# A change to a kernel

A Trainium2 kernel in Tile. Each change is traced through the code before it is run; then its result is given, and at the end why.

## The inputs

From the reference program:

~~~python
D_MODEL = 1024
BATCH = 1
SEQ = 512
DEPTH = 2
N_MIXERS = 2
SB_HEADS = 16
SB_HEAD_DIM = D_MODEL // SB_HEADS
Q_BLOCK = 128
HG_EXPAND = 128
HG_HEADS = D_MODEL // HG_EXPAND
HG_KEY_DIM = HG_EXPAND
HG_VAL_DIM = D_MODEL // HG_HEADS
HG_CHUNK = 64
D_FF = 4 * D_MODEL
N_SB = (DEPTH + N_MIXERS - 1) // N_MIXERS
N_HG = DEPTH // N_MIXERS
EPS = 1e-6
CHUNK = 64
CONV_K = 4
GLA_HEADS = 4
GLA_DK = 64
GLA_DV = 128
GLA_QK = GLA_HEADS * GLA_DK
GLA_WIDTH = GLA_HEADS * GLA_DV
GLA_GATE_RANK = 16
GLA_GATE_TEMP = 16.0
DIFF_HEADS = 4
DIFF_DH = 64
DIFF_DV = 2 * DIFF_DH
DIFF_QK = DIFF_HEADS * 2 * DIFF_DH
DIFF_WIDTH = DIFF_HEADS * DIFF_DV
MIX_WIDTH = GLA_WIDTH + DIFF_WIDTH
GLA_CONV_WIDTH = 2 * GLA_QK + GLA_WIDTH
SPLIT_SIZES = (GLA_QK, GLA_QK, GLA_WIDTH, GLA_GATE_RANK, GLA_WIDTH,
               DIFF_QK, DIFF_QK, DIFF_WIDTH, DIFF_WIDTH)
IN_WIDTH = 2 * GLA_QK + 2 * GLA_WIDTH + GLA_GATE_RANK + 2 * DIFF_QK + 2 * DIFF_WIDTH
_drawn_inputs = setup_inputs
def setup_inputs(seed=0):
    out = dict(first_inputs(seed))
    for name, value in second_inputs(seed + 1).items():
        if name != "x":
            out[name + "_2"] = value
    return out
def setup_inputs(seed=0):
    import zlib
    import numpy as np
    out = dict(_drawn_inputs(seed))
    spreads = {}
    factors = {'norm_gains': 2.988,
     'sb_q_gain': 8.0,
     'sb_k_gain': 8.0,
     'hg_norm_gain': 8.0,
     'b_ada_2': 3.701,
     'norm_g_2': 8.0,
     'w_gk_2': 3.286,
     'b_gk_2': 8.0,
     'gla_norm_g_2': 8.0,
     'qn_g_2': 8.0,
     'kn_g_2': 8.0,
     'lam_q1_2': 8.0,
     'lam_k1_2': 8.0,
     'lam_q2_2': 6.952,
     'lam_k2_2': 8.0,
     'diff_norm_g_2': 8.0}
    for name, (base, spread) in spreads.items():
        noise = np.random.default_rng([zlib.crc32(name.encode()), seed]).standard_normal(out[name].shape)
        drawn = base * np.exp(spread * noise) if base else spread * noise
        out[name] = __import__('jax').numpy.asarray(drawn.astype(out[name].dtype))
    for name, factor in factors.items():
        out[name] = (out[name] * factor).astype(out[name].dtype)
    return out
~~~

## The kernel

This version passes the check below. Parts that the changes do not touch are left out, as marked.

~~~python
import math
from contextlib import ExitStack
import concourse.bass as bass
import concourse.tile as tile
from concourse import mybir
from concourse._compat import with_exitstack
F32 = mybir.dt.float32
F32R = mybir.dt.float32r
BF16 = mybir.dt.bfloat16
U8 = mybir.dt.uint8
AF = mybir.ActivationFunctionType
ALU = mybir.AluOpType
AX = mybir.AxisListType
PSUM = bass.MemoryType.PSUM
T = 512
D = 1024
NK = 8
EPS = 1e-6
NEG = -1.0e30
UNIT = 2048
WBUFS = 3
LOOK = 2
SV_COLS = {}
def _sv_layout():
    pos = 0
    for name, n in (
        ("ng", 32), ("sbq", 1), ("sbk", 1), ("lbl", 8), ("hgn", 1), ("c", 8), ("bada", 48),
        ("ng2", 16), ("conv", 64), ("bgk", 4), ("glan", 2), ("qn", 2), ("kn", 2), ("lam", 8),
        ("dn", 2),
    ):
        SV_COLS[name] = pos
# ... lines 32 to 45 stand in the diff
        self.loaded = 0
        self.made = 0
    def load_to(self, u):
        while self.loaded <= min(u, self.n - 1):
            t = self.pool.tile([128, UNIT], F32, tag="raw", name="raw", bufs=2)
            self.nc.sync.dma_start(out=t, in_=self.blob[self.loaded])
            self.raw[self.loaded] = t
            self.loaded += 1
    def make_to(self, h):
        nc = self.nc
        while self.made <= min(h, 2 * self.n - 1):
            u, j = divmod(self.made, 2)
            self.load_to(u + 1)
            src = self.raw[u][:, j * 1024:(j + 1) * 1024]
# ... lines 60 to 87 stand in the diff
        return pp.tile(list(shape), F32, tag=tag, name=tag, bufs={"mm": 3, "z": 3, "tp": 1, "o": 1}[tag])
    S.preload_act_table_set("natural_log_exp_and_others")
    sv = cp.tile([128, SV_N], F32, name="sv")
    cst = cp.tile([128, 5, 128], F32, name="cst")
    msk = cp.tile([128, 6, 32], U8, name="msk")
    wgk = cp.tile([128, 128], F32, name="wgk")
# ... lines 94 to 96 left out
    xh = [cp.tile([128, T], F32R, name=f"xh{k}") for k in range(NK)]
    xl = [cp.tile([128, T], F32R, name=f"xl{k}") for k in range(NK)]
    mods = cp.tile([128, 2, 24], F32, name="mods")
    cact = cp.tile([128, 8], F32, name="cact")
    lbt = cp.tile([128, 4, 8], F32, name="lbt")
# ... lines 102 to 108 stand in the diff
        if k == 3:
            ws.load_to(0)
    nc.sync.dma_start(out=cst, in_=consts_d)
    mtmp = sp.tile([128, 6, 32], F32, tag="A", name="mtmp", bufs=BUFS["A"])
# ... lines 113 to 115 left out
    ident, ones, bones = cst[:, 0], cst[:, 1], cst[:, 2]
# ... lines 117 to 119 left out
    lam_init = [0.8 - 0.6 * math.exp(-0.3 * l) for l in range(2)]
    for i, val in enumerate((EPS, math.log(0.125), math.log(1.0 - lam_init[0]), math.log(1.0 - lam_init[1]))):
        G.memset(kc[:, i:i + 1], val)
    EPSC, LN8, LNI = kc[:, 0:1], kc[:, 1:2], (kc[:, 2:3], kc[:, 3:4])
    def col(name, i=0):
        return sv[:, SV_COLS[name] + i:SV_COLS[name] + i + 1]
    def act(out, in_, func, scale=1.0, bias=0.0, accum=None):
        kw = {"accum_out": accum} if accum is not None else {}
        S.activation(out=out, in_=in_, func=func, scale=scale, bias=bias, **kw)
    def tt(out, a, b, op):
        V.tensor_tensor(out=out, in0=a, in1=b, op=op)
    def stt(out, a, s, b, op0, op1):
        V.scalar_tensor_tensor(out=out, in0=a, scalar=s, in1=b, op0=op0, op1=op1)
    def sig_ls(src, n=T):
        a = sb("A", (128, n))
        act(a, src, AF.Abs)
        act(a, a, AF.Exp, scale=-1.0)
        act(a, a, AF.Ln, bias=1.0)
        ls = sb("S", (128, n))
        stt(ls, src, 0.0, a, ALU.min, ALU.subtract)
        return ls
# ... lines 141 to 170 stand in the diff
            sum_t[0] = sb("C")
            act(sum_t[0], x[0], AF.Square)
        else:
            a = sb("A")
# ... lines 175 to 182 stand in the diff
        rsqrt(Rt, p, D)
        if tok:
            p = ps("tp")
            for b in range(4):
                PE.transpose(p[:, b * 128:(b + 1) * 128], Rt[:, b * 128:(b + 1) * 128], ident)
            V.tensor_copy(rtok, p.rearrange("p (b c) -> p b c", c=128)[:, :, 0])
    def mm3(p, w, hs, ls_, j, first, last):
        wh, wl = w
        a, b = wh[:, j * 128:(j + 1) * 128], wl[:, j * 128:(j + 1) * 128]
# ... lines 192 to 207 stand in the diff
                for t in range(4):
                    th, tl = xh[k][:, t * 128:(t + 1) * 128], xl[k][:, t * 128:(t + 1) * 128]
                    PE.matmul(p[t], lhsT=th, rhs=a, start=k == 0, stop=False)
# ... lines 211 to 219 stand in the diff
    def width(unit):
        return sum((qb + 1) * 128 for qb, _ in unit)
    def scores(qn, kn, r, unit, mask):
        z = ps("z")
        for qb, off in unit:
# ... lines 225 to 229 left out
    def transp(w, wt, unit, on_act):
        p = ps("tp")
        for b in range(width(unit) // 128):
            PE.transpose(p[:, b * 128:(b + 1) * 128], w[:, b * 128:(b + 1) * 128], ident)
        for qb, off in unit:
            n = (qb + 1) * 128
            o = wt[:, qb * 512:qb * 512 + n]
            if on_act:
                S.copy(o, p[:, off:off + n])
            else:
                V.tensor_copy(o, p[:, off:off + n])
# ... lines 241 to 252 stand in the diff
                    V.tensor_scalar(out=vt[t][j], in0=p[t], scalar1=rtok[:, t:t + 1], scalar2=None, op0=ALU.mult)
# ... lines 254 to 262 stand in the diff
        PE.matmul(p, lhsT=bones, rhs=sq, start=True, stop=True)
        rs = sb("S")
        rsqrt(rs, p, 64, bias)
# ... lines 266 to 281 stand in the diff
            a = sb("A", (128, w))
            act(a, z, AF.Abs)
            act(a, a, AF.Exp, scale=-1.0)
            act(a, a, AF.Ln, bias=1.0)
            spl = sb("S", (128, w))
            stt(spl, z, 0.0, a, ALU.max, ALU.add)
            c = sb("C", (128, w))
            for qb, off in unit:
                n = (qb + 1) * 128
                hi = off + n - 1
                lo = off - 1 if off else None
                V.tensor_tensor_scan(out=c[:, hi:lo:-1], data0=ones[:, 0:1].to_broadcast([128, n]),
                                     data1=spl[:, hi:lo:-1], initial=0.0, op0=ALU.mult, op1=ALU.add)
# ... lines 295 to 311 stand in the diff
    def ada_part(l, j):
        acc = sb("s", (128, 1024))
        for kk in range(4):
            t = sp.tile([128, UNIT], F32, tag="raw", name="raw", bufs=2)
            nc.sync.dma_start(out=t, in_=ada[(l * 3 + j) * 4 + kk])
            for e in range(2):
                k = kk * 2 + e
                src = t[:, e * 1024:(e + 1) * 1024]
                if k == 0:
                    V.tensor_scalar(out=acc, in0=src, scalar1=cact[:, 0:1], scalar2=None, op0=ALU.mult)
                else:
                    stt(acc, src, cact[:, k:k + 1], acc, ALU.mult, ALU.add)
        p = ps("tp", (128, 8))
        for i in range(8):
# ... lines 326 to 371 stand in the diff
        ls = sig_ls(f)
        e = sb("A")
        act(e, f, AF.Exp, scale=-1.0)
        act(e, e, AF.Ln, scale=lb, bias=1.0)
        k = sb("Q")
        G.tensor_tensor(out=k, in0=ls, in1=f, op=ALU.subtract)
        act(k, k, AF.Exp)
# ... lines 379 to 462 stand in the diff
        p = ps("tp")
        PE.matmul(p, lhsT=ones, rhs=sq, start=True, stop=True)
        rs = sb("S")
        rsqrt(rs, p, 128, bias)
        stt(oc, oc, gain, rs, ALU.mult, ALU.mult)
# ... lines 468 to 488 stand in the diff
    gp = cp.tile([128, 2, 8], F32, name="gp")
# ... lines 490 to 522 stand in the diff
                for m in range(2):
                    z = scores(qn, kn, 64 * m, unit, cb[:, 2])
                    e = sb("Q", (128, w))
                    for qb, off in unit:
                        n = (qb + 1) * 128
                        i = qb * 2 + m
# ... lines 529 to 535 stand in the diff
                    i = qb * 2
                    V.reciprocal(out=st[:, 2, i:i + 2], in_=st[:, 1, i:i + 2])
                    tt(st[:, 2, i + 1:i + 2], st[:, 2, i + 1:i + 2], nlam, ALU.mult)
                    e0, e1 = es[0][:, off:off + n], es[1][:, off:off + n]
# ... lines 540 to 584 stand in the diff
            for j in range(3):
                s_ = 3 - j
                stt(u[:, s_:], p[:, 0:T - s_], sv[:, c0 + j:c0 + j + 1], u[:, s_:], ALU.mult, ALU.add)
            ls = sig_ls(u)
            act(ls, ls, AF.Exp)
            stt(u, ls, post, u, ALU.mult, ALU.mult)
            return u
        def to_tok(src, tag):
            p = ps("tp")
            for b in range(4):
                PE.transpose(p[:, b * 128:(b + 1) * 128], src[:, b * 128:(b + 1) * 128], ident)
# ... lines 596 to 708 stand in the diff
    def put(name, a):
        c = SV_COLS[name]
        sv[:a.shape[0], c:c + a.shape[1]] = a
# ... lines 712 to 714 left out
        return np.concatenate([a, a], axis=1).T
# ... lines 716 to 730 left out
    wgk = np.zeros((4, 32, 128), np.float32)
    wgk[:, :16] = f["w_gk_2"].reshape(2, 16, 2, 128).transpose(0, 2, 1, 3).reshape(4, 16, 128)
    wgk = wgk.reshape(128, 128)
    i = np.arange(128)
    consts = np.zeros((128, 5, 128), np.float32)
# ... lines 736 to 740 left out
    masks = np.zeros((128, 6, 32), np.float32)
    s, t = (i % 32)[:, None], np.arange(32)[None]
    masks[:, 0] = s == t
    for j, m in enumerate((1, 2, 4, 8, 16)):
# ... lines 745 to 760 stand in the diff
~~~

## The check

Each version is built for the chip and then run in the instruction-level simulator with its race detector on. The run must end, and the outputs must be finite and agree with the reference within bounds. A version can fail by a data race, a semaphore race, a deadlock, NaN or inf, wrong values, a read of memory that it has not written, or a refusal by the build. The simulator fills memory that was never written with NaN and refuses most reads of bytes that still belong to an earlier tile. Tile gives a tile its slot at its first write; tiles of one tag take their slots in the order in which the code first writes them, while other ready work may be reordered; a deadlock over slots is found when the kernel is built. The race detector takes semaphore waits and drains, with what follows from them, as order. Queue order serves between TensorE's matmuls and transposes, except in the row-tile case below; on another engine it does not order a compute instruction's write after an earlier compute instruction's read, whatever the distance. It also counts as data races, when nothing orders them, two engines on one PSUM bank and 32-partition quadrant, reads included; two matmuls from different row tiles of one tiling mode into one bank and quadrant; and two Pool instructions in which different Q7 cores both read or both write the same 16 partitions, the cores being counted from each operand's start partition. A wait on an engine's compute instruction covers its earlier compute instructions. Most reads of SBUF or PSUM bytes last written under another tensor's name are refused, padding included.

## Change 1, to the kernel above

~~~diff
--- before.py
+++ after.py
@@ -32,14 +32,12 @@
         pos += n
     return pos
 SV_N = _sv_layout()
-SEC_PAIRS = [
-    (1552, 2064), (1680, 2192), (1808, 2320), (1936, 2448),
-    (1024, 256), (384, 0), (128, 512), (640, 768), (896, 1040),
-    (1168, 1296), (1424, 3088), (3216, 3344), (3472, 3472),
-]
+N_UNITS = 137
 class Stream:
-    def __init__(self, nc, pool, blob, n_units):
-        self.nc, self.pool, self.blob, self.n = nc, pool, blob, n_units
+    def __init__(self, nc, pool, blob, order):
+        self.nc, self.pool, self.blob, self.n = nc, pool, blob, blob.shape[0]
+        self.order = order
+        self.on_pool = False
         self.raw = {}
         self.parts = {}
         self.pos = 0
@@ -60,28 +58,32 @@
             wh = self.pool.tile([128, 1024], F32R, tag="wh", name="wh", bufs=WBUFS)
             wl = self.pool.tile([128, 1024], F32R, tag="wl", name="wl", bufs=WBUFS)
             nc.scalar.copy(wh, src)
-            nc.vector.tensor_tensor(out=wl, in0=src, in1=wh.bitcast(F32), op=ALU.subtract)
+            eng = nc.gpsimd if self.on_pool else nc.vector
+            eng.tensor_tensor(out=wl, in0=src, in1=wh.bitcast(F32), op=ALU.subtract)
             self.parts[self.made] = (wh, wl)
             if j == 1:
                 del self.raw[u]
             self.made += 1
-    def next(self):
+    def next(self, spec):
+        self.order.append(spec)
         self.make_to(self.pos + LOOK)
         r = self.parts.pop(self.pos)
         self.pos += 1
         return r
-    def skip(self):
-        self.make_to(self.pos + LOOK)
-        self.parts.pop(self.pos)
-        self.pos += 1
+def merge(*lists):
+    items = []
+    for j, steps in enumerate(lists):
+        items += [((i + 0.5) / len(steps), j, i, f) for i, f in enumerate(steps)]
+    for _, _, _, f in sorted(items, key=lambda e: e[:3]):
+        f()
 @with_exitstack
-def block_kernel(ctx: ExitStack, tc, xt, blob, ada, sv_d, wgk_d, consts_d, masks_d, out):
+def block_kernel(ctx: ExitStack, tc, order, xt, blob, ada, sv_d, wgk_d, consts_d, masks_d, out):
     nc = tc.nc
     V, S, G, PE = nc.vector, nc.scalar, nc.gpsimd, nc.tensor
     cp = ctx.enter_context(tc.tile_pool(name="cp", bufs=1))
     sp = ctx.enter_context(tc.tile_pool(name="sp", bufs=1))
     pp = ctx.enter_context(tc.tile_pool(name="pp", bufs=1, space=PSUM))
-    BUFS = {"A": 3, "S": 4, "C": 4, "Q": 10, "v": 8, "s": 2, "D": 2, "st": 4}
+    BUFS = {"hh": 9, "hl": 9, "A": 3, "S": 3, "C": 3, "Q": 12, "v": 8, "s": 2, "D": 2, "st": 4}
     def sb(tag, shape=(128, T), dtype=F32):
         return sp.tile(list(shape), dtype, tag=tag, name=tag, bufs=BUFS[tag])
     def ps(tag, shape=(128, T)):
@@ -102,7 +104,7 @@
     Rt = cp.tile([128, T], F32, name="Rt")
     rtok = cp.tile([128, 4], F32, name="rtok")
     lamt = cp.tile([128, 2, 4], F32, name="lamt")
-    ws = Stream(nc, sp, blob, blob.shape[0])
+    ws = Stream(nc, sp, blob, order)
     nc.sync.dma_start(out=sv, in_=sv_d)
     for k in range(NK):
         nc.sync.dma_start(out=x[k], in_=xt[:, k, :])
@@ -141,30 +143,6 @@
     def rsqrt(out, in_, n, bias=0.0):
         act(out, in_, AF.Ln, scale=1.0 / n, bias=EPSC)
         act(out, out, AF.Exp, scale=-0.5, bias=bias)
-    def split(h, l, src):
-        S.copy(h, src)
-        tt(l, src, h.bitcast(F32), ALU.subtract)
-    ls = sig_ls(sv[:, SV_COLS["c"]:SV_COLS["c"] + 8], 8)
-    act(ls, ls, AF.Exp)
-    tt(cact, ls, sv[:, SV_COLS["c"]:SV_COLS["c"] + 8], ALU.mult)
-    lg = sv[:, SV_COLS["lbl"]:SV_COLS["lbl"] + 8]
-    tt(lbt[:, 0], lg, lg, ALU.max)
-    tt(lbt[:, 0], lg, lbt[:, 0], ALU.subtract)
-    act(lbt[:, 0], lbt[:, 0], AF.Exp)
-    V.reciprocal(out=lbt[:, 1], in_=lbt[:, 0])
-    tt(lbt[:, 0], lbt[:, 0], lbt[:, 1], ALU.mult)
-    tt(lbt[:, 2], lbt[:, 0], lbt[:, 0], ALU.subtract)
-    V.tensor_scalar(out=lbt[:, 3], in0=lbt[:, 2], scalar1=-1.0, scalar2=1.0, op0=ALU.mult, op1=ALU.add)
-    for l in range(2):
-        lp = sp.tile([64, 2], F32, tag="lp", name="lp", bufs=2)
-        c0 = SV_COLS["lam"] + 4 * l
-        for i in range(2):
-            tt(lp[:, i:i + 1], sv[0:64, c0 + 2 * i:c0 + 2 * i + 1], sv[0:64, c0 + 2 * i + 1:c0 + 2 * i + 2], ALU.mult)
-        p = ps("tp", (128, 2))
-        PE.matmul(p, lhsT=ones[0:64, :], rhs=lp, start=True, stop=True)
-        act(lamt[:, l, 0:2], p, AF.Exp)
-        tt(lamt[:, l, 2:3], lamt[:, l, 1:2], lamt[:, l, 0:1], ALU.subtract)
-        V.tensor_scalar(out=lamt[:, l, 3:4], in0=lamt[:, l, 2:3], scalar1=lam_init[l], scalar2=None, op0=ALU.subtract)
     sum_t = [None]
     def norm_chunk(k, gain=None):
         if k == 0:
@@ -175,8 +153,10 @@
             act(a, x[k], AF.Square)
             G.tensor_tensor(out=sum_t[0], in0=sum_t[0], in1=a, op=ALU.add)
         if gain is not None:
-            act(xh[k], x[k], AF.Copy, scale=gain)
-            stt(xl[k], x[k], gain, xh[k].bitcast(F32), ALU.mult, ALU.subtract)
+            norm_operand(k, gain)
+    def norm_operand(k, gain):
+        act(xh[k], x[k], AF.Copy, scale=gain)
+        stt(xl[k], x[k], gain, xh[k].bitcast(F32), ALU.mult, ALU.subtract)
     def norm_end(tok=False):
         p = ps("tp")
         PE.matmul(p, lhsT=ones, rhs=sum_t[0], start=True, stop=True)
@@ -192,16 +172,16 @@
         PE.matmul(p, lhsT=a, rhs=hs, start=first, stop=False)
         PE.matmul(p, lhsT=a, rhs=ls_, start=False, stop=False)
         PE.matmul(p, lhsT=b, rhs=hs, start=False, stop=last)
-    def proj(hs, ls_):
-        w = ws.next()
+    def proj(spec, hs=xh, ls_=xl):
+        w = ws.next(("T",) + spec)
         p = ps("mm")
         for k in range(NK):
             mm3(p, w, hs[k], ls_[k], k, k == 0, k == NK - 1)
         return p
-    def proj_tok():
+    def proj_tok(name, l, c):
         p = [ps("mm"), ps("mm"), ps("mm"), ps("o")]
         for hf in range(4):
-            wh, wl = ws.next()
+            wh, wl = ws.next(("V", name, l, 256 * hf, c))
             for kk in range(2):
                 k = hf * 2 + kk
                 a, b = wh[:, kk * 512:(kk + 1) * 512], wl[:, kk * 512:(kk + 1) * 512]
@@ -211,9 +191,11 @@
                     PE.matmul(p[t], lhsT=th, rhs=b, start=False, stop=False)
                     PE.matmul(p[t], lhsT=tl, rhs=a, start=False, stop=k == NK - 1)
         return p
-    def hid(n):
-        return [(sp.tile([128, T], F32R, tag="hh", name="hh", bufs=9),
-                 sp.tile([128, T], F32R, tag="hl", name="hl", bufs=9)) for _ in range(n)]
+    def pair(src):
+        h, l = (sp.tile([128, T], F32R, tag=t, name=t, bufs=9) for t in ("hh", "hl"))
+        S.copy(h, src)
+        tt(l, src, h.bitcast(F32), ALU.subtract)
+        return h, l
     def wo_gain(k, layer):
         norm_chunk(k, gain=col("ng", (layer * 2 + 1) * 8 + k))
     UNITS = (((0, 0), (2, 128)), ((3, 0),), ((1, 0),))
@@ -241,12 +223,35 @@
     def wt_rhs(wt, sbk):
         return wt.rearrange("p (q s t) -> p q s t", q=4, s=4)[:, sbk:4, sbk, :]
     for k in range(NK):
-        norm_chunk(k, gain=col("ng", k))
+        norm_operand(k, col("ng", k))
+    for k in range(NK):
+        norm_chunk(k)
     norm_end(tok=True)
-    def v_tok(scale):
+    ls = sig_ls(sv[:, SV_COLS["c"]:SV_COLS["c"] + 8], 8)
+    act(ls, ls, AF.Exp)
+    tt(cact, ls, sv[:, SV_COLS["c"]:SV_COLS["c"] + 8], ALU.mult)
+    lg = sv[:, SV_COLS["lbl"]:SV_COLS["lbl"] + 8]
+    tt(lbt[:, 0], lg, lg, ALU.max)
+    tt(lbt[:, 0], lg, lbt[:, 0], ALU.subtract)
+    act(lbt[:, 0], lbt[:, 0], AF.Exp)
+    V.reciprocal(out=lbt[:, 1], in_=lbt[:, 0])
+    tt(lbt[:, 0], lbt[:, 0], lbt[:, 1], ALU.mult)
+    tt(lbt[:, 2], lbt[:, 0], lbt[:, 0], ALU.subtract)
+    V.tensor_scalar(out=lbt[:, 3], in0=lbt[:, 2], scalar1=-1.0, scalar2=1.0, op0=ALU.mult, op1=ALU.add)
+    for l in range(2):
+        lp = sp.tile([64, 2], F32, tag="lp", name="lp", bufs=2)
+        c0 = SV_COLS["lam"] + 4 * l
+        for i in range(2):
+            tt(lp[:, i:i + 1], sv[0:64, c0 + 2 * i:c0 + 2 * i + 1], sv[0:64, c0 + 2 * i + 1:c0 + 2 * i + 2], ALU.mult)
+        p = ps("tp", (128, 2))
+        PE.matmul(p, lhsT=ones[0:64, :], rhs=lp, start=True, stop=True)
+        act(lamt[:, l, 0:2], p, AF.Exp)
+        tt(lamt[:, l, 2:3], lamt[:, l, 1:2], lamt[:, l, 0:1], ALU.subtract)
+        V.tensor_scalar(out=lamt[:, l, 3:4], in0=lamt[:, l, 2:3], scalar1=lam_init[l], scalar2=None, op0=ALU.subtract)
+    def v_tok(name):
         vt = [[None, None] for _ in range(4)]
         for j in range(2):
-            p = proj_tok()
+            p = proj_tok(name, 0, 2048 + 512 * j)
             for t in range(4):
                 vt[t][j] = sb("v")
                 if t % 2:
@@ -254,9 +259,10 @@
                 else:
                     act(vt[t][j], p[t], AF.Copy, scale=rtok[:, t:t + 1])
         return vt
-    vt = v_tok(True)
-    op = hid(8)
-    def headnorm(src, gain, bias, from_psum=False):
+    ws.on_pool = True
+    vt = v_tok("sb_w_qkv")
+    op = {}
+    def headnorm(src, gain, bias):
         sq = sb("A")
         act(sq, src, AF.Square)
         p = ps("tp")
@@ -266,16 +272,19 @@
         r = sb("Q")
         stt(r, src, gain, rs, ALU.mult, ALU.mult)
         return r
-    for pr in range(8):
-        qk = []
-        for i in range(2):
-            p = proj(xh, xl)
+    def sb_proj(pr):
+        def tile_(i):
+            p = proj(("sb_w_qkv", 0, 0, i * D + 128 * pr))
             t = sb("C")
             tt(t, p, Rt, ALU.mult)
-            qk.append(headnorm(t, col(("sbq", "sbk")[i]), LN8 if i == 0 else 0.0))
-        qn, kn = qk
-        wts = [sb("s", (128, 2048)) for _ in range(2)]
-        for u in range(6):
+            qks[pr, i] = headnorm(t, col(("sbq", "sbk")[i]), LN8 if i == 0 else 0.0)
+        return [lambda: tile_(0), lambda: tile_(1)] if pr < 8 else []
+    def sb_att(pr):
+        wts = []
+        def unit_(u):
+            if u == 0:
+                wts.extend(sb("s", (128, 2048)) for _ in range(2))
+            qn, kn = qks[pr, 0], qks[pr, 1]
             hd, unit = u % 2, UNITS[u // 2]
             w = width(unit)
             z = scores(qn, kn, 64 * hd, unit, cb[:, 1])[:, 0:w]
@@ -295,17 +304,25 @@
             tt(c, z, c, ALU.subtract)
             act(c, c, AF.Exp)
             transp(c, wts[hd], unit, hd)
-        o = ps("o")
-        for sbk in range(4):
-            for hd in range(2):
-                h = 2 * pr + hd
-                PE.matmul(o[64 * hd:64 * hd + 64, sbk * 128:], lhsT=vt[sbk][h // 8][:, (h % 8) * 64:(h % 8) * 64 + 64],
-                          rhs=wt_rhs(wts[hd], sbk), start=sbk == 0, stop=sbk == 3)
-        split(op[pr][0], op[pr][1], o)
-    def out_proj(op, layer):
-        hs, ls_ = [a for a, _ in op], [b for _, b in op]
+        def av():
+            o = ps("o")
+            for sbk in range(4):
+                for hd in range(2):
+                    h = 2 * pr + hd
+                    PE.matmul(o[64 * hd:64 * hd + 64, sbk * 128:], lhsT=vt[sbk][h // 8][:, (h % 8) * 64:(h % 8) * 64 + 64],
+                              rhs=wt_rhs(wts[hd], sbk), start=sbk == 0, stop=sbk == 3)
+            op[pr] = pair(o)
+        return [lambda u=u: unit_(u) for u in range(6)] + [av]
+    qks = {}
+    merge(sb_proj(0))
+    merge(sb_proj(1))
+    for pr in range(8):
+        merge(sb_att(pr), sb_proj(pr + 2))
+    ws.on_pool = False
+    def out_proj(op, name, layer):
+        hs, ls_ = [op[k][0] for k in range(NK)], [op[k][1] for k in range(NK)]
         for i in range(NK):
-            p = proj(hs, ls_)
+            p = proj((name, 0, 0, 128 * i), hs, ls_)
             tt(x[i], x[i], p, ALU.add)
             wo_gain(i, layer)
         norm_end()
@@ -326,46 +343,47 @@
             PE.matmul(p[:, i:i + 1], lhsT=acc[:, i * 128:(i + 1) * 128], rhs=ones[:, 0:1], start=True, stop=True)
         c0 = SV_COLS["bada"] + l * 24 + j * 8
         tt(mods[:, l, j * 8:(j + 1) * 8], p, sv[:, c0:c0 + 8], ALU.add)
-    def mlp(after, ada_l):
+    def mlp(after, l):
+        nh = iter(range(32))
         def w1():
-            p = proj(xh, xl)
+            p = proj(("mlp_w1", l, 0, 128 * next(nh)))
             a = sb("A")
             stt(a, p, 0.0, Rt, ALU.max, ALU.mult)
             sq = sb("S")
             act(sq, a, AF.Square)
-            (h, l), = hid(1)
-            split(h, l, sq)
-            return h, l
+            return pair(sq)
         cur = [w1() for _ in range(8)]
         for g in range(4):
             nxt = [w1()] if g < 3 else []
             hs, ls_ = [a for a, _ in cur], [b for _, b in cur]
             if g < 3:
-                ada_part(ada_l, g)
+                ada_part(l, g)
             for i in range(NK):
-                p = proj(hs, ls_)
+                p = proj(("mlp_w2", l, 1024 * g, 128 * i), hs, ls_)
                 tt(x[i], x[i], p, ALU.add)
                 if g == 3:
                     after(i)
             if g < 3:
                 nxt += [w1() for _ in range(7)]
             cur = nxt
-    out_proj(op, 0)
+    out_proj(op, "sb_w_o", 0)
     def after0(i):
         norm_chunk(i, gain=col("ng", 16 + i))
     mlp(after0, 0)
     norm_end(tok=True)
-    vt = v_tok(True)
-    op = hid(8)
+    vt = v_tok("hg_w_in")
+    op = {}
     STs = [sb("s", (128, 4, 512)) for _ in range(2)]
     for t in STs:
         V.memset(t, 0.0)
     D32s = [sb("D", (128, 4, 32)) for _ in range(2)]
     for t in D32s:
         V.memset(t, 0.0)
-    def hg_head(h):
+    hgs = {}
+    one = ones[:, 0:1]
+    def hg_f(h):
         lb, omlb = lbt[:, 2, h:h + 1], lbt[:, 3, h:h + 1]
-        p = proj(xh, xl)
+        p = proj(("hg_w_in", 0, 0, D + 128 * h))
         f = sb("Q")
         tt(f, p, Rt, ALU.mult)
         G.tensor_scalar(out=f, in0=f, scalar1=3.0e38, scalar2=-40.0, op0=ALU.min, op1=ALU.max)
@@ -379,84 +397,94 @@
         G.tensor_scalar(out=k, in0=k, scalar1=omlb, scalar2=1.0, op0=ALU.mult, op1=ALU.mult)
         G.tensor_tensor(out=ls, in0=ls, in1=e, op=ALU.add)
         b1, b5 = f, sb("Q")
-        one = ones[:, 0:1]
         V.tensor_tensor_scan(out=b5, data0=one.to_broadcast([128, T]), data1=ls, initial=0.0, op0=ALU.mult, op1=ALU.add)
         for t in range(4):
             r = slice(t * 128, (t + 1) * 128)
             V.tensor_tensor_scan(out=b1[:, r], data0=one.to_broadcast([128, 128]), data1=ls[:, r], initial=0.0,
                                  op0=ALU.mult, op1=ALU.add)
-        p = proj(xh, xl)
+        hgs[h, "k"], hgs[h, 1], hgs[h, 5] = k, b1, b5
+    def hg_q(h):
+        p = proj(("hg_w_in", 0, 0, 128 * h))
         q = sb("Q")
         tt(q, p, Rt, ALU.mult)
         ls = sig_ls(q)
         act(ls, ls, AF.Exp)
         tt(q, q, ls, ALU.mult)
+        hgs[h, "q"] = q
+    def level(h, m):
+        k, q = hgs[h, "k"], hgs[h, "q"]
+        b = hgs[h, 1] if m <= 64 else hgs[h, 5]
+        bv = b.rearrange("p (n w m) -> p n w m", w=2, m=m)
+        n = T // (2 * m)
+        d = sb("C")
+        dv = d.rearrange("p (n w m) -> p n w m", w=2, m=m)
+        r = bv[:, :, 0, m - 1:m].to_broadcast([128, n, m])
+        G.tensor_tensor(out=dv[:, :, 0], in0=r, in1=bv[:, :, 0], op=ALU.subtract)
+        G.tensor_tensor(out=dv[:, :, 1], in0=bv[:, :, 1], in1=r, op=ALU.subtract)
+        act(d, d, AF.Exp)
+        xx = sb("S")
+        xv = xx.rearrange("p (n w m) -> p n w m", w=2, m=m)
+        tt(xv[:, :, 0], dv[:, :, 0], k.rearrange("p (n w m) -> p n w m", w=2, m=m)[:, :, 0], ALU.mult)
+        tt(xv[:, :, 1], dv[:, :, 1], q.rearrange("p (n w m) -> p n w m", w=2, m=m)[:, :, 1], ALU.mult)
+        return xx
+    def hg_tree(h):
         ST, D32 = STs[h % 2], D32s[h % 2]
-        def level(m):
-            b = b1 if m <= 64 else b5
-            bv = b.rearrange("p (n w m) -> p n w m", w=2, m=m)
-            n = T // (2 * m)
-            d = sb("C")
-            dv = d.rearrange("p (n w m) -> p n w m", w=2, m=m)
-            r = bv[:, :, 0, m - 1:m].to_broadcast([128, n, m])
-            G.tensor_tensor(out=dv[:, :, 0], in0=r, in1=bv[:, :, 0], op=ALU.subtract)
-            G.tensor_tensor(out=dv[:, :, 1], in0=bv[:, :, 1], in1=r, op=ALU.subtract)
-            act(d, d, AF.Exp)
-            xx = sb("S")
-            xv = xx.rearrange("p (n w m) -> p n w m", w=2, m=m)
-            kv = k.rearrange("p (n w m) -> p n w m", w=2, m=m)
-            qv = q.rearrange("p (n w m) -> p n w m", w=2, m=m)
-            tt(xv[:, :, 0], dv[:, :, 0], kv[:, :, 0], ALU.mult)
-            tt(xv[:, :, 1], dv[:, :, 1], qv[:, :, 1], ALU.mult)
-            return xx
-        z = None
-        for i, m in enumerate((0, 1, 2, 4, 8, 16)):
-            a, bq = (k, q) if m == 0 else (level(m),) * 2
+        zs = [None]
+        def small(i, m):
+            a, bq = (hgs[h, "k"], hgs[h, "q"]) if m == 0 else (level(h, m),) * 2
             if i in (0, 4):
-                z = ps("z", (128, 4, 4, 32))
+                zs[0] = ps("z", (128, 4, 4, 32))
+            z = zs[0]
             for t in range(4):
                 for c in range(4):
                     r = slice(t * 128 + c * 32, t * 128 + c * 32 + 32)
                     PE.matmul(z[c * 32:(c + 1) * 32, i % 4, t, :], lhsT=a[:, r], rhs=bq[:, r], start=True, stop=True)
             V.copy_predicated(out=D32, mask=msk[:, i:i + 1, :].to_broadcast([128, 4, 32]), data=z[:, i % 4])
-        xx = level(32)
-        for t in range(4):
+        def l32():
+            xx, z = level(h, 32), zs[0]
+            for t in range(4):
+                for c in range(2):
+                    r = t * 128 + c * 64
+                    PE.matmul(z[c * 64:c * 64 + 32, 2, t, :], lhsT=xx[:, r:r + 32], rhs=xx[:, r + 32:r + 64],
+                              start=True, stop=True)
+            for c in range(4):
+                S.copy(diag_ap(ST, c * 32, c * 32 + 32, c * 32, 32), D32[c * 32:(c + 1) * 32])
             for c in range(2):
-                r = t * 128 + c * 64
-                PE.matmul(z[c * 64:c * 64 + 32, 2, t, :], lhsT=xx[:, r:r + 32], rhs=xx[:, r + 32:r + 64], start=True, stop=True)
-        for c in range(4):
-            S.copy(diag_ap(ST, c * 32, c * 32 + 32, c * 32, 32), D32[c * 32:(c + 1) * 32])
-        for c in range(2):
-            S.copy(diag_ap(ST, c * 64, c * 64 + 32, c * 64 + 32, 32), z[c * 64:c * 64 + 32, 2])
-        xx = level(64)
-        z = ps("z", (128, 512))
-        z4 = z[:, 0:256].rearrange("p (t c) -> p t c", t=4)
-        for t in range(4):
-            r = t * 128
-            PE.matmul(z4[0:64, t], lhsT=xx[:, r:r + 64], rhs=xx[:, r + 64:r + 128], start=True, stop=True)
-        S.copy(diag_ap(ST, 0, 64, 64, 64), z4[0:64])
-        xx = level(128)
-        for i in range(2):
-            r = i * 256
-            PE.matmul(z[:, 256 + i * 128:256 + (i + 1) * 128], lhsT=xx[:, r:r + 128], rhs=xx[:, r + 128:r + 256],
-                      start=True, stop=True)
-        for i in range(2):
-            V.tensor_copy(ST[:, 2 * i, 256 * i + 128:256 * i + 256], z[:, 256 + i * 128:256 + (i + 1) * 128])
-        xx = level(256)
-        z = ps("z", (128, 2, 256))
-        for i in range(2):
-            PE.matmul(z[:, i], lhsT=xx[:, i * 128:(i + 1) * 128], rhs=xx[:, 256:512], start=True, stop=True)
-        V.tensor_copy(ST[:, 0:2, 256:512], z)
-        o = ps("o")
-        for sbk in range(4):
-            PE.matmul(o[:, sbk * 128:], lhsT=vt[sbk][h // 4][:, (h % 4) * 128:(h % 4) * 128 + 128],
-                      rhs=ST[:, sbk, sbk * 128:], start=sbk == 0, stop=sbk == 3)
-        return onorm(o, col("hgn"), 0.0)
+                S.copy(diag_ap(ST, c * 64, c * 64 + 32, c * 64 + 32, 32), z[c * 64:c * 64 + 32, 2])
+        def l64():
+            xx, z = level(h, 64), zs[0]
+            z4 = z[:, 0:256].rearrange("p (t c) -> p t c", t=4)
+            for t in range(4):
+                r = t * 128
+                PE.matmul(z4[0:64, t], lhsT=xx[:, r:r + 64], rhs=xx[:, r + 64:r + 128], start=True, stop=True)
+            S.copy(diag_ap(ST, 0, 64, 64, 64), z4[0:64])
+        def l128():
+            xx = level(h, 128)
+            zs[0] = z = ps("z", (128, 512))
+            for i in range(2):
+                r = i * 256
+                PE.matmul(z[:, 256 + i * 128:256 + (i + 1) * 128], lhsT=xx[:, r:r + 128], rhs=xx[:, r + 128:r + 256],
+                          start=True, stop=True)
+            for i in range(2):
+                V.tensor_copy(ST[:, 2 * i, 256 * i + 128:256 * i + 256], z[:, 256 + i * 128:256 + (i + 1) * 128])
+        def l256():
+            xx = level(h, 256)
+            z = ps("z", (128, 2, 256))
+            for i in range(2):
+                PE.matmul(z[:, i], lhsT=xx[:, i * 128:(i + 1) * 128], rhs=xx[:, 256:512], start=True, stop=True)
+            V.tensor_copy(ST[:, 0:2, 256:512], z)
+        def fin():
+            o = ps("o")
+            for sbk in range(4):
+                PE.matmul(o[:, sbk * 128:], lhsT=vt[sbk][h // 4][:, (h % 4) * 128:(h % 4) * 128 + 128],
+                          rhs=ST[:, sbk, sbk * 128:], start=sbk == 0, stop=sbk == 3)
+            ons[h] = onorm(o, col("hgn"), 0.0, "Q")
+        return [l256, l128, l64] + [lambda i=i, m=m: small(i, m) for i, m in enumerate((0, 1, 2, 4, 8, 16))] + [l32, fin]
     def diag_ap(ST, p0, p1, off, w):
         f = ST.rearrange("p s t -> p (s t)")[p0:p1, off:]
         return bass.AP(tensor=f.tensor, offset=f.offset, ap=[list(f.ap[0]), [640, 4], [1, w]])
-    def onorm(o, gain, bias):
-        oc = sb("Q")
+    def onorm(o, gain, bias, tag):
+        oc = sb(tag)
         S.copy(oc, o)
         sq = sb("A")
         act(sq, oc, AF.Square)
@@ -468,21 +496,24 @@
         return oc
     ons = {}
     def hg_gate(h):
-        p = proj(xh, xl)
+        p = proj(("hg_w_in", 0, 0, 3 * D + 128 * h))
         g = sb("C")
         tt(g, p, Rt, ALU.mult)
         ls = sig_ls(g)
         act(ls, ls, AF.Exp)
         on = ons.pop(h)
         tt(on, on, ls, ALU.mult)
-        split(op[h][0], op[h][1], on)
-    for step in HG_ORDER:
-        if step[0] == "fq":
-            ons[step[1]] = hg_head(step[1])
-        else:
-            hg_gate(step[1])
-            hg_gate(step[1] + 1)
-    out_proj(op, 1)
+        op[h] = pair(on)
+    def F(f, *a):
+        return lambda: f(*a)
+    hg_back = [[F(hg_f, h), F(hg_q, h)] for h in range(8)]
+    merge(hg_back[0])
+    for h in range(8):
+        back = hg_back[h + 1] if h < 7 else [F(hg_gate, 5)]
+        merge(hg_tree(h), back + ([F(hg_gate, h - 2)] if h >= 2 and h < 7 else []))
+    hg_gate(6)
+    hg_gate(7)
+    out_proj(op, "hg_w_o", 1)
     def after1(i):
         norm_chunk(i)
     mlp(after1, 1)
@@ -490,33 +521,22 @@
     for l in range(2):
         c0 = SV_COLS["ng2"] + l * 8
         stt(gp[:, l], mods[:, l, 8:16], 1.0, sv[:, c0:c0 + 8], ALU.add, ALU.mult)
-    for l in range(2):
-        norm_end()
-        for k in range(NK):
-            t = sb("C")
-            stt(t, x[k], gp[:, l, k:k + 1], Rt, ALU.mult, ALU.mult)
-            sh = mods[:, l, k:k + 1]
-            act(xh[k], t, AF.Identity, bias=sh)
-            stt(xl[k], t, sh, xh[k].bitcast(F32), ALU.add, ALU.subtract)
-        p = proj_tok()
-        dvt = []
-        for t in range(4):
-            dvt.append(sb("v"))
-            if t % 2:
-                V.tensor_copy(dvt[t], p[t])
-            else:
-                S.copy(dvt[t], p[t])
-        op = hid(8)
-        fin = {}
+    def second_layer(l, dvt):
+        op = {}
+        fin, qks, gl = {}, {}, {}
         nlam = lamt[:, l, 3:4]
-        for h in range(4):
-            qk = []
-            for i in range(2):
-                p = proj(xh, xl)
-                qk.append(headnorm(p, col(("qn", "kn")[i], l), LN8 if i == 0 else 0.0))
-            qn, kn = qk
-            wt = sb("s", (128, 2048))
-            for u, unit in enumerate(UNITS):
+        def win(c):
+            return proj(("w_in_2", l, 0, c))
+        def d_proj(h, i):
+            p = win(1552 + 512 * i + 128 * h)
+            qks[h, i] = headnorm(p, col(("qn", "kn")[i], l), LN8 if i == 0 else 0.0)
+        def d_att(h):
+            wts = []
+            def unit_(u):
+                if u == 0:
+                    wts.append(sb("s", (128, 2048)))
+                unit, wt = UNITS[u], wts[0]
+                qn, kn = qks[h, 0], qks[h, 1]
                 w = width(unit)
                 st = sb("st", (128, 3, 8))
                 es = []
@@ -529,7 +549,8 @@
                         V.reduce_max(out=st[:, 0, i:i + 1], in_=z[:, off:off + n], axis=AX.X)
                         V.tensor_scalar(out=st[:, 0, i:i + 1], in0=st[:, 0, i:i + 1], scalar1=-1.0, scalar2=None,
                                         op0=ALU.mult)
-                        act(e[:, off:off + n], z[:, off:off + n], AF.Exp, bias=st[:, 0, i:i + 1], accum=st[:, 1, i:i + 1])
+                        act(e[:, off:off + n], z[:, off:off + n], AF.Exp, bias=st[:, 0, i:i + 1],
+                            accum=st[:, 1, i:i + 1])
                     es.append(e)
                 for qb, off in unit:
                     n = (qb + 1) * 128
@@ -540,45 +561,44 @@
                     act(e1, e1, AF.Copy, scale=st[:, 2, i + 1:i + 2])
                     stt(e0, e0, st[:, 2, i:i + 1], e1, ALU.mult, ALU.add)
                 transp(es[0], wt, unit, u % 2)
-            o = ps("o")
-            for sbk in range(4):
-                PE.matmul(o[:, sbk * 128:], lhsT=dvt[sbk][:, h * 128:(h + 1) * 128], rhs=wt_rhs(wt, sbk),
-                          start=sbk == 0, stop=sbk == 3)
-            on = onorm(o, col("dn", l), LNI[l])
-            fin[4 + h] = sb("v")
-            G.tensor_copy(fin[4 + h], on)
-        p = proj(xh, xl)
-        glr = sb("C")
-        for i in range(2):
-            g0 = 64 * l + 32 * i
-            S.copy(glr[g0:g0 + 32], p[0:32])
-        bsc, aend = [], []
-        for i in range(2):
-            g0 = 64 * l + 32 * i
-            p = ps("mm")
-            PE.matmul(p, lhsT=wgk[g0:g0 + 32], rhs=glr[g0:g0 + 32], start=True, stop=True)
-            bg = col("bgk", 2 * l + i)
-            a = sb("A")
-            act(a, p, AF.Abs, bias=bg)
-            act(a, a, AF.Exp, scale=-1.0)
-            act(a, a, AF.Ln, bias=1.0)
-            y = sb("S")
-            V.tensor_scalar(out=y, in0=p, scalar1=bg, scalar2=0.0, op0=ALU.add, op1=ALU.min)
-            G.tensor_tensor(out=y, in0=y, in1=a, op=ALU.subtract)
-            b = sb("Q")
-            for n in range(8):
-                r = slice(n * 64, n * 64 + 64)
-                V.tensor_tensor_scan(out=b[:, r], data0=ones[:, 0:1].to_broadcast([128, 64]), data1=y[:, r],
-                                     initial=0.0, op0=ALU.mult, op1=ALU.add)
-            b3 = b.rearrange("p (n c) -> p n c", c=64)
-            ae = sb("st", (128, 8))
-            act(ae, b3[:, :, 63], AF.Exp, scale=1.0 / 16.0)
-            aend.append(ae)
-            G.tensor_tensor(out=b3, in0=b3[:, :, 63:64].to_broadcast([128, 8, 64]), in1=b3, op=ALU.subtract)
-            act(b, b, AF.Exp, scale=1.0 / 16.0)
-            bsc.append(b)
+            def av():
+                o = ps("o")
+                for sbk in range(4):
+                    PE.matmul(o[:, sbk * 128:], lhsT=dvt[sbk][:, h * 128:(h + 1) * 128], rhs=wt_rhs(wts[0], sbk),
+                              start=sbk == 0, stop=sbk == 3)
+                fin[4 + h] = onorm(o, col("dn", l), LNI[l], "v")
+            return [F(unit_, u) for u in range(3)] + [av]
+        def g_decay():
+            p = win(1024)
+            glr = sb("C")
+            for i in range(2):
+                g0 = 64 * l + 32 * i
+                S.copy(glr[g0:g0 + 32], p[0:32])
+            for i in range(2):
+                g0 = 64 * l + 32 * i
+                p = ps("mm")
+                PE.matmul(p, lhsT=wgk[g0:g0 + 32], rhs=glr[g0:g0 + 32], start=True, stop=True)
+                bg = col("bgk", 2 * l + i)
+                a = sb("A")
+                act(a, p, AF.Abs, bias=bg)
+                act(a, a, AF.Exp, scale=-1.0)
+                act(a, a, AF.Ln, bias=1.0)
+                y = sb("S")
+                V.tensor_scalar(out=y, in0=p, scalar1=bg, scalar2=0.0, op0=ALU.add, op1=ALU.min)
+                G.tensor_tensor(out=y, in0=y, in1=a, op=ALU.subtract)
+                b = sb("Q")
+                for n in range(8):
+                    r = slice(n * 64, n * 64 + 64)
+                    V.tensor_tensor_scan(out=b[:, r], data0=one.to_broadcast([128, 64]), data1=y[:, r],
+                                         initial=0.0, op0=ALU.mult, op1=ALU.add)
+                b3 = b.rearrange("p (n c) -> p n c", c=64)
+                ae = sb("st", (128, 8))
+                act(ae, b3[:, :, 63], AF.Exp, scale=1.0 / 16.0)
+                G.tensor_tensor(out=b3, in0=b3[:, :, 63:64].to_broadcast([128, 8, 64]), in1=b3, op=ALU.subtract)
+                act(b, b, AF.Exp, scale=1.0 / 16.0)
+                gl["a", i], gl["b", i] = ae, b
         def conv(ch, post, tag):
-            p = proj(xh, xl)
+            p = win(128 * ch)
             c0 = SV_COLS["conv"] + (l * 8 + ch) * 4
             u = sb(tag)
             act(u, p, AF.Copy, scale=sv[:, c0 + 3:c0 + 4])
@@ -596,113 +616,88 @@
             t = sb(tag)
             V.tensor_copy(t, p)
             return t.rearrange("p (b c) -> p b c", c=128)
-        kdt = []
-        for i in range(2):
+        def g_k(i):
             u = conv(2 + i, 1.0, "C")
-            tt(u, u, bsc[i], ALU.mult)
-            kdt.append(to_tok(u, "Q"))
-        gq = [conv(i, 0.125, "Q") for i in range(2)]
-        for pr in range(2):
-            vtk = []
-            for j in range(2):
-                u = conv(4 + 2 * pr + j, 1.0, "C")
-                vtk.append(to_tok(u, "Q"))
+            tt(u, u, gl["b", i], ALU.mult)
+            gl["k", i] = to_tok(u, ("hh", "hl")[i])
+        def g_q(i):
+            gl["q", i] = conv(i, 0.125, ("hh", "hl")[i])
+        def g_v(j):
+            gl["v", j] = to_tok(conv(4 + j, 1.0, "C"), ("hh", "hl")[j % 2])
+        def g_state(pr):
+            kd, ae = gl["k", pr], gl["a", pr]
             st8 = sb("s", (128, 8, 128))
+            gl["s", pr] = st8
             zz = [ps("z", (128, 4, 128)) for _ in range(2)]
             for n in range(8):
                 tb, c = n // 2, 64 * (n % 2)
                 z = zz[n % 2][:, tb]
                 for j in range(2):
-                    PE.matmul(z[64 * j:64 * j + 64], lhsT=kdt[pr][c:c + 64, tb, 64 * j:64 * j + 64],
-                              rhs=vtk[j][c:c + 64, tb, :], start=True, stop=True)
+                    PE.matmul(z[64 * j:64 * j + 64], lhsT=kd[c:c + 64, tb, 64 * j:64 * j + 64],
+                              rhs=gl["v", 2 * pr + j][c:c + 64, tb, :], start=True, stop=True)
                 if n == 0:
                     V.tensor_copy(st8[:, 0], z)
                 else:
-                    stt(st8[:, n], st8[:, n - 1], aend[pr][:, n:n + 1], z, ALU.mult, ALU.add)
-            for j in range(2):
-                o = ps("o")
-                for n in range(8):
-                    r = slice(n * 64, n * 64 + 64)
-                    PE.matmul(o[:, r], lhsT=st8[64 * j:64 * j + 64, n, :], rhs=gq[pr][64 * j:64 * j + 64, r],
-                              start=True, stop=True)
-                fin[2 * pr + j] = onorm(o, col("glan", l), 0.0)
-        for h in range(8):
-            p = proj(xh, xl)
+                    stt(st8[:, n], st8[:, n - 1], ae[:, n:n + 1], z, ALU.mult, ALU.add)
+        def g_out(pr, j):
+            st8, q = gl["s", pr], gl["q", pr]
+            o = ps("o")
+            for n in range(8):
+                r = slice(n * 64, n * 64 + 64)
+                PE.matmul(o[:, r], lhsT=st8[64 * j:64 * j + 64, n, :], rhs=q[64 * j:64 * j + 64, r],
+                          start=True, stop=True)
+            fin[2 * pr + j] = onorm(o, col("glan", l), 0.0, "Q")
+        def gate(h):
+            p = win((1040 if h < 4 else 3088) + 128 * (h % 4))
             ls = sig_ls(p)
             act(ls, ls, AF.Exp)
             tt(ls, ls, p, ALU.mult)
             tt(ls, ls, fin[h], ALU.mult)
-            split(op[h][0], op[h][1], ls)
-        ws.skip()
-        hs, ls_ = [a for a, _ in op], [b for _, b in op]
+            op[h] = pair(ls)
+        for i in range(2):
+            d_proj(0, i)
+        merge(d_att(0), [F(d_proj, 1, i) for i in range(2)] + [g_decay, F(g_k, 0)])
+        merge(d_att(1), [F(d_proj, 2, i) for i in range(2)] + [F(g_k, 1), F(g_q, 0)])
+        merge(d_att(2), [F(d_proj, 3, i) for i in range(2)] + [F(g_q, 1), F(g_v, 0)])
+        merge(d_att(3), [F(g_v, j) for j in range(1, 4)] + [F(gate, 4)])
+        merge([F(g_state, 0), F(g_out, 0, 0), F(g_out, 0, 1), F(g_state, 1), F(g_out, 1, 0), F(g_out, 1, 1)],
+              [F(gate, h) for h in (5, 6, 7)])
+        for h in range(4):
+            gate(h)
+        hs, ls_ = [op[k][0] for k in range(NK)], [op[k][1] for k in range(NK)]
         for i in range(NK):
-            p = proj(hs, ls_)
+            p = proj(("w_out_2", l, 0, 128 * i), hs, ls_)
             stt(x[i], p, mods[:, l, 16 + i:17 + i], x[i], ALU.mult, ALU.add)
             if l == 0:
                 norm_chunk(i)
             else:
                 nc.sync.dma_start(out=out[:, i, :], in_=x[i])
-HG_ORDER = (
-    ("fq", 0), ("fq", 1), ("fq", 2), ("g", 0), ("fq", 3), ("fq", 4), ("g", 2), ("fq", 5), ("fq", 6),
-    ("g", 4), ("fq", 7), ("g", 6),
-)
-def _t_units(w, tiles):
-    import numpy as np
-    r = w.reshape(8, 128, w.shape[1])
-    out = []
-    for a in range(0, len(tiles), 2):
-        out.append(np.stack([r[:, :, c:c + 128].transpose(1, 0, 2) for c in tiles[a:a + 2]], axis=1).reshape(128, UNIT))
-    return out
-def _v_units(w, c):
-    r = w[:, c:c + 512].reshape(2, 4, 128, 512)
-    return [r[i].transpose(1, 0, 2).reshape(128, UNIT) for i in range(2)]
-def _pack(inp):
+    for l in range(2):
+        norm_end()
+        for k in range(NK):
+            t = sb("C")
+            stt(t, x[k], gp[:, l, k:k + 1], Rt, ALU.mult, ALU.mult)
+            sh = mods[:, l, k:k + 1]
+            act(xh[k], t, AF.Identity, bias=sh)
+            stt(xl[k], t, sh, xh[k].bitcast(F32), ALU.add, ALU.subtract)
+        p = proj_tok("w_in_2", l, 2576)
+        dvt = []
+        for t in range(4):
+            dvt.append(sb("v"))
+            if t % 2:
+                V.tensor_copy(dvt[t], p[t])
+            else:
+                S.copy(dvt[t], p[t])
+        second_layer(l, dvt)
+def _pack(inp, order):
     import numpy as np
     f = {k: np.asarray(v) for k, v in inp.items()}
-    allt = [128 * i for i in range(8)]
-    units = []
-    wq = f["sb_w_qkv"][0]
-    units += _v_units(wq, 2048) + _v_units(wq, 2560)
-    for p in range(8):
-        units += _t_units(wq, [128 * p, 1024 + 128 * p])
-    units += _t_units(f["sb_w_o"][0], allt)
-    def mlp(l):
-        w1, w2 = f["mlp_w1"][l], f["mlp_w2"][l]
-        seq = [(0, t) for t in range(8)]
-        for g in range(4):
-            if g < 3:
-                seq.append((0, (g + 1) * 8))
-            seq += [(1, g, i) for i in range(8)]
-            if g < 3:
-                seq += [(0, (g + 1) * 8 + t) for t in range(1, 8)]
-        tiles = []
-        for s in seq:
-            if s[0] == 0:
-                tiles.append((w1, 128 * s[1]))
-            else:
-                tiles.append((w2[s[1] * 1024:(s[1] + 1) * 1024], 128 * s[2]))
-        out = []
-        for a in range(0, len(tiles), 2):
-            out.append(np.stack([w.reshape(8, 128, w.shape[1])[:, :, c:c + 128].transpose(1, 0, 2)
-                                 for w, c in tiles[a:a + 2]], axis=1).reshape(128, UNIT))
-        return out
-    units += mlp(0)
-    wh = f["hg_w_in"][0]
-    units += _v_units(wh, 2048) + _v_units(wh, 2560)
-    for kind, h in HG_ORDER:
-        if kind == "fq":
-            units += _t_units(wh, [1024 + 128 * h, 128 * h])
-        else:
-            units += _t_units(wh, [3072 + 128 * h, 3072 + 128 * (h + 1)])
-    units += _t_units(f["hg_w_o"][0], allt)
-    units += mlp(1)
-    for l in range(2):
-        wi = f["w_in_2"][l]
-        units += _v_units(wi, 2576)
-        for a, b in SEC_PAIRS:
-            units += _t_units(wi, [a, b])
-        units += _t_units(f["w_out_2"][l], allt)
-    blob = np.stack(units)
+    blob = np.zeros((N_UNITS, 128, 2, 1024), np.float32)
+    for i, (kind, name, l, r, c) in enumerate(order):
+        w = f[name][l]
+        rows, n = (1024, 128) if kind == "T" else (256, 512)
+        blob[i // 2, :, i % 2] = w[r:r + rows, c:c + n].reshape(-1, 128, n).transpose(1, 0, 2).reshape(128, 1024)
+    blob = blob.reshape(N_UNITS, 128, UNIT)
     wa = f["w_ada_2"].reshape(2, 4, 2, 128, 3, 1024)
     ada = np.ascontiguousarray(wa.transpose(0, 4, 1, 3, 2, 5)).reshape(24, 128, UNIT)
     sv = np.zeros((128, SV_N), np.float32)
@@ -745,16 +740,23 @@
         masks[:, j + 1] = (s // (2 * m) == t // (2 * m)) & (s % (2 * m) < m) & (t % (2 * m) >= m)
     xt = np.ascontiguousarray(f["x"][0].T.reshape(8, 128, T).transpose(1, 0, 2))
     return {"xt": xt, "blob": blob, "ada": ada, "sv": sv, "wgk": wgk, "consts": consts, "masks": masks}
+IN_SHAPES = {
+    "xt": (128, NK, T), "blob": (N_UNITS, 128, UNIT), "ada": (24, 128, UNIT), "sv": (128, SV_N),
+    "wgk": (128, 128), "consts": (128, 5, 128), "masks": (128, 6, 32),
+}
+def build(nc, order, wrap=lambda tc: tc):
+    args = [nc.dram_tensor(n, a, F32, kind="ExternalInput").ap() for n, a in IN_SHAPES.items()]
+    args.append(nc.dram_tensor("out", (128, NK, T), F32, kind="ExternalOutput").ap())
+    with tile.TileContext(nc) as tc:
+        block_kernel(wrap(tc), order, *args)
 def kernel(**inputs):
     import numpy as _np
     import concourse.bacc as _bacc
     from concourse.bass_utils import run_bass_kernel_spmd as _run
-    arrays = _pack(inputs)
     nc = _bacc.Bacc("TRN2", target_bir_lowering=False, num_devices=1)
-    args = [nc.dram_tensor(n, a.shape, mybir.dt.from_np(a.dtype), kind="ExternalInput").ap() for n, a in arrays.items()]
-    args.append(nc.dram_tensor("out", (128, NK, T), F32, kind="ExternalOutput").ap())
-    with tile.TileContext(nc) as tc:
-        block_kernel(tc, *args)
+    order = []
+    build(nc, order)
+    arrays = _pack(inputs, order)
     r = _run(nc, [arrays], core_ids=[0])
     o = _np.asarray(r.results[0]["out"]).transpose(1, 0, 2).reshape(D, T).T
     return _np.ascontiguousarray(o)[None]
~~~

### Trace

1. Hunks in order.
 - SEC_PAIRS goes, `N_UNITS = 137` comes. `Stream` records `order`; `next` takes a `spec` and `skip` goes; `wl` may be written by `nc.gpsimd`. `merge` is added.
 - BUFS: hh 9, hl 9 listed, S 4→3, C 4→3, Q 10→12.
 - The block for `cact`, `lbt`, `lamt` moves behind `norm_end`; `norm_operand` is split off.
 - `proj`/`proj_tok` take specs; `hid` becomes `pair`.
 - The attention, HGRN and second-layer loops become step lists run by `merge`.
 - HGRN levels run 256, 128, 64, small ones, 32.
 - `onorm` takes a tag; GLA operands move to hh/hl.
 - `_pack` fills the blob from `order`; `build` uses fixed shapes.

2. Does the weight count match 137? First part: v 2·4=8, q/k 16, w_o 8, MLP 32+32=64, sum 96. HGRN: v 8, f/q/gate 24, w_o 8, MLP 64, sum 104. Each last layer: v 4, `d_proj` 8, decay 1, conv k/q/v 2+2+4, gates 8, out 8, sum 37. Total 96+104+74 = 274 = 2·137. The dropped `skip` corresponds to the old duplicate pair (3472, 3472).

3. Does each half hold the right weight? Spec i goes to `blob[i // 2, :, i % 2]`; `make_to` reads unit `made // 2`, half j, and `next` pops `pos` after appending spec number pos. T: 1024×128 becomes [p, 8·128], which `mm3` slices by j·128. V: 256 rows give two 512-wide chunks, matching `kk` and `256 * hf`.
 Columns: `win(1024)` decay, 1040+128h gates, 1552/2064 q/k, 2576 v, 3088+128·3=3472, ending at 3600 = IN_WIDTH. HGRN uses f at D, q at 0, v at 2048, gate at 3D, as the old pairs did. The weights follow the code order by construction.

4. Is `wl` on GpSimd legal? src, wh and wl are SBUF tiles; no PSUM. All start at partition 0 with 128 partitions, so each Q7 core keeps its own 16. The dtype is that of the vector form. `on_pool` is reset before `out_proj`. No operand rule is broken.

5. Moved setup: are reads still behind writes? `rsqrt` and `col` precede it. `norm_operand` for all k writes xh/xl, then `norm_chunk(k)` starts `sum_t` at k=0. `cact` is first read in `ada_part`, `lbt` in `hg_f`, `lamt` in `second_layer`, all later.

6. Slots of `raw`: could `ada_part` now starve? In both versions 32 specs precede MLP 0 and the inner order is unchanged. At the first call pos=41 and made=43; unit 21 is half used and 22 is loaded. Making piece 43 does not depend on the ada load, so unit 21 is released. For MLP 1, 136 specs precede, even again. The pattern holds.

7. First attention. `merge` sorts by (fraction, list, index), so each list keeps its order. Q: qn and kn of pr, pr+1, pr+2, six of 12. At pr=0 units read `qks[0, i]`, made by `merge(sb_proj(0))`; at pr=5 projection 7 is made; at 6 and 7 the second list is empty and its `len` is never divided by. s: two wts, released by `av`, the last attention step. hh/hl: one pair per pr, eight of 9. tp, o and z are used and emptied within a step.

8. HGRN values. `l256` writes `ST[:, 0:2, 256:512]`; `l128` the blocks at columns 128–256 and 384–512; `l64` the 64-blocks; `l32` the 32-blocks and D32 diagonals. They are disjoint, so reversing the order changes nothing. z: `l128` sets `zs[0]` and uses columns 256–511, `l64` uses 0–255 of it. `small` makes a new z at i=0 and i=4; `l32` uses index 2 of the second while i=4,5 used 0 and 1. Every element read was written by its matmul; `start=True` clears bits, not data, as the Trainium skill's PSUM page states, so sharing a bank is harmless with nothing accumulating there.

9. HGRN slots. Q per head: f (later b1), k, b5, q, then `ons`. In merge h=3: head 3 has 4, head 4 gets 4, ons[1] and ons[2] make 10. `hg_gate(1)` is at 5/6=0.83, `fin` at 10.5/11=0.95, so with head 3's four counted as held to the end `fin` makes at most 10; even without that release it would be at most 11 of 12. By the same count h=0 and 1 need at most 9 and 10. At h=7 only gate 5 runs, then gates 6 and 7. S with 3: `ls` in `hg_f`, `xx`, `rs` each die inside their own step. C with 3: `d`, `g` likewise; `sum_t` lives only across out_proj and MLP ends, where nothing else holds C.

10. Last layers: the st tag has 4 slots and `gl["a", 0]`, `gl["a", 1]` now stay from `g_decay` through later units. Can that block? Two slots remain, and a unit's `st` dies inside the unit. A rotating ring would block, but slots come from a free pool. The passing version confirms it: ten Q slots with five Q tiles per head would put oc of head 2 (index 14) on ons[0] (index 4), whose gate came later. So held slots are passed over.

11. hh/hl: k0, q0, v0, v2 in hh and k1, q1, v1, v3 in hl, four each; gates 4–7 add four pairs, eight of 9. Gates 0–3 follow all `g_state` and `g_out`, which release the four; final total eight. F32 and F32R tiles have equal size, and each is wholly written before reading: `to_tok` copies 512 columns, `conv` starts with a full `act`.
 v: four dvt plus fin[4..7], eight of 8; dvt goes free at `av` of head 3, gates free fin. Q: q/k of two heads 4, es 2, bsc 2, eight; fin[0..3] come later. s: one wt or successive st8.

12. Dictionary order: `g_decay` precedes `g_k(0)` in one list; g_q(0), g_q(1) precede `g_out`; g_v(0..3) precede `g_state`; gate(4) needs fin[4] from `d_att(0)`. `one`, `F`, `onorm`, `diag_ap` are bound before their calls.
 Row tiles: `zz[n % 2]` keeps partitions 0–63 and 64–127 of the contraction in separate banks; `g_out` j=0 and j=1 use successive o tiles, the second waiting on the copy of the first.

13. Space: S −1, C −1, Q +2, each [128, 512] fp32; growth is zero. `IN_SHAPES` follows the parameter order, all F32, as the arrays are.

14. Forecast: no fault found. The riskiest new hold is ae in st over the interleaved units; it closes with `"st": 4` and the free pool, since each unit frees its own `st`. A pass is expected, with remaining doubt about slot scheduling under the interleaving.

Verdict before the run: it passes the check (chance of passing: 86 in 100).

### Result

The version passed the check.

## Why change 1 passed

A near version deadlocked:

~~~text
DeadlockException: Deadlock detected!
Tile Q_5844 (needed by I-5845, InstTensorTensor from kernel.py::132) is waiting for a slot of tag 'Q' (without tag= or offset=, a tile's tag is its name) of pool 'sp' (bufs=10); all of that tag's slots are held by Q_5235, Q_5275, Q_5382, Q_5394, Q_5399, Q_5541, Q_5578, Q_5685, Q_5697, Q_5702.
Tile C_6011 (needed by I-6012, InstTensorTensor from kernel.py::425) is waiting for a slot of tag 'C' (without tag= or offset=, a tile's tag is its name) of pool 'sp' (bufs=4); all of that tag's slots are held by C_5854, C_5865, C_5909, C_5987.
[cut]
~~~

From that version to this one (the hunks that bear on the fault; 12 others are left out):

~~~diff
--- before.py
+++ after.py
@@ -84,5 +84,5 @@
     sp = ctx.enter_context(tc.tile_pool(name="sp", bufs=1))
     pp = ctx.enter_context(tc.tile_pool(name="pp", bufs=1, space=PSUM))
-    BUFS = {"A": 3, "S": 4, "C": 4, "Q": 10, "v": 8, "s": 2, "D": 2, "st": 4}
+    BUFS = {"hh": 9, "hl": 9, "A": 3, "S": 3, "C": 3, "Q": 12, "v": 8, "s": 2, "D": 2, "st": 4}
     def sb(tag, shape=(128, T), dtype=F32):
         return sp.tile(list(shape), dtype, tag=tag, name=tag, bufs=BUFS[tag])
@@ -483,5 +480,5 @@
                           rhs=ST[:, sbk, sbk * 128:], start=sbk == 0, stop=sbk == 3)
             ons[h] = onorm(o, col("hgn"), 0.0, "Q")
-        return [lambda i=i, m=m: small(i, m) for i, m in enumerate((0, 1, 2, 4, 8, 16))] + [l32, l64, l128, l256, fin]
+        return [l256, l128, l64] + [lambda i=i, m=m: small(i, m) for i, m in enumerate((0, 1, 2, 4, 8, 16))] + [l32, fin]
     def diag_ap(ST, p0, p1, off, w):
         f = ST.rearrange("p s t -> p (s t)")[p0:p1, off:]
@@ -507,17 +504,13 @@
         on = ons.pop(h)
         tt(on, on, ls, ALU.mult)
-        split(op[h][0], op[h][1], on)
+        op[h] = pair(on)
     def F(f, *a):
         return lambda: f(*a)
     hg_back = [[F(hg_f, h), F(hg_q, h)] for h in range(8)]
-    for h in (0, 1):
-        merge(hg_back[h])
-    back = hg_back[2:] + [[], []]
-    for h in range(4):
-        back[2 + h].append(F(hg_gate, h))
-    back[6] += [F(hg_gate, 4), F(hg_gate, 5)]
-    back[7] += [F(hg_gate, 6)]
+    merge(hg_back[0])
     for h in range(8):
-        merge(hg_tree(h), back[h])
+        back = hg_back[h + 1] if h < 7 else [F(hg_gate, 5)]
+        merge(hg_tree(h), back + ([F(hg_gate, h - 2)] if h >= 2 and h < 7 else []))
+    hg_gate(6)
     hg_gate(7)
     out_proj(op, "hg_w_o", 1)
@@ -627,9 +620,9 @@
             u = conv(2 + i, 1.0, "C")
             tt(u, u, gl["b", i], ALU.mult)
-            gl["k", i] = to_tok(u, "Q")
+            gl["k", i] = to_tok(u, ("hh", "hl")[i])
         def g_q(i):
-            gl["q", i] = conv(i, 0.125, "Q")
+            gl["q", i] = conv(i, 0.125, ("hh", "hl")[i])
         def g_v(j):
-            gl["v", j] = to_tok(conv(4 + j, 1.0, "C"), "Q")
+            gl["v", j] = to_tok(conv(4 + j, 1.0, "C"), ("hh", "hl")[j % 2])
         def g_state(pr):
             kd, ae = gl["k", pr], gl["a", pr]
~~~

The likeliest place to break is slot demand in the HGRN heads.

Each head takes f (reused as `b1`), `k`, `b5` and `q` from tag Q, holds each until the last level of its tree that reads it, and leaves one `ons` tile until its gate.

The near version ran `hg_back` for heads 0 and 1 first. It then merged `hg_tree(h)` with the projections of head h+2: up to three heads, 3·4 = 12 tiles, plus waiting `ons`, against `"Q": 10`. Its first gate came only in the merge of tree 2.

Its message fits. A Q tile needed by a tensor-tensor waits on ten held Q slots, and a C tile waits on four held C slots. The instruction at `kernel.py::425` is likely the subtract in `level`. The message does not say which head owns which tile.

The passing version prepares one head ahead, `hg_back[h + 1]`, and gates with `F(hg_gate, h - 2)`. Demand is at most two heads (8) plus up to three `ons`, 11 of `"Q": 12`. Running `l256, l128` first also ends the use of `b5` early, so 11 is an upper bound.

In the last layers `to_tok(u, ("hh", "hl")[i])` and its companions take the GLA operands off Q; whether the near version's last layers would also have blocked is not run.

The deciding rule, that a tile waits until a slot of its tag is free, comes from the message.

On a chip. No chip run of this version is shown, and a pass in the simulator leaves that open.

The trace in hindsight. The forecast was right. Step 9 decided it: 10 at h=3, at most 11 of 12, recounted the same.

One false step: step 9, "`sum_t` lives only across out_proj and MLP ends". `norm_chunk` also runs in the opening loop and, for l == 0, after `w_out_2`. No other C tile is held there either, so the conclusion stands.

The other counts recompute: 274 = 2·137, 43 pieces made, eight of 9 in hh and hl, zero space growth.

The result settles the doubt over interleaved slots, in step 10 too, where the free pool was inferred from the passing kernel. Step 14 ranks st as the riskiest hold; the near run shows Q and C as the tags that blocked.

To carry over. When a change interleaves heads, count for each tag the tiles alive at the widest merge, including results waiting for a later step, against that tag's `bufs`.
